# A change to a kernel

A Trainium2 kernel in Tile for eight cores. Each change is traced through the code before it is run; then its result is given, and at the end why.

## The inputs

From the reference program:

~~~python
D_MODEL = 1024
BATCH = 1
SEQ = 512
DEPTH = 1
DIFF_HEADS = 4
DIFF_HD = 64
DIFF_VD = 2 * DIFF_HD
DIFF_W = DIFF_HEADS * DIFF_VD
NSA_HEADS = 8
NSA_KV = 2
NSA_GQ = NSA_HEADS // NSA_KV
NSA_HD = 64
NSA_W = NSA_HEADS * NSA_HD
MIX_W = DIFF_W + NSA_W
CMP_LEN = 32
CMP_STRIDE = 16
CMP_HIDDEN = 256
SLC_BLOCK = 64
SLC_TOPK = 16
WINDOW = 512
Q_BLOCK = 128
SLC_Q_CHUNK = 64
N_BUCKETS = 32
MAX_DISTANCE = 128
N_BIAS_HEADS = DIFF_HEADS + NSA_HEADS
D_FF = -(-8 * D_MODEL // (3 * 256)) * 256
NSA_KV_W = NSA_KV * NSA_HD
N_IN = 3 * DIFF_HEADS * 2 * DIFF_HD + NSA_W + 6 * NSA_KV_W + 3 * NSA_HEADS
NEG = -1e30
EPS = 1e-6
kernel_name = "hymba_diff_nsa_block"
_drawn_inputs = setup_float32
def setup_float32(seed: int = 0) -> dict:
    key = jax.random.key(0)
    ks = jax.random.split(key, 24)
    f32 = jnp.float32
    nrm = lambda k, shape, s: (jax.random.normal(k, shape, f32) * s)
    gain = lambda k, shape: 1.0 + 0.05 * jax.random.normal(k, shape, f32)
    L = DEPTH
    return {
        "x": jax.random.normal(ks[0], (BATCH, SEQ, D_MODEL), f32),
        "norm1": gain(ks[1], (L, D_MODEL)),
        "w_in": nrm(ks[2], (L, D_MODEL, N_IN), D_MODEL ** -0.5),
        "lambda_q1": nrm(ks[3], (L, DIFF_HD), 0.1),
        "lambda_k1": nrm(ks[4], (L, DIFF_HD), 0.1),
        "lambda_q2": nrm(ks[5], (L, DIFF_HD), 0.1),
        "lambda_k2": nrm(ks[6], (L, DIFF_HD), 0.1),
        "diff_subln": gain(ks[7], (L, DIFF_VD)),
        "cmp_pos_k": nrm(ks[8], (L, CMP_LEN, NSA_HD), 0.5),
        "cmp_w1_k": nrm(ks[9], (L, CMP_LEN * NSA_HD, CMP_HIDDEN), (CMP_LEN * NSA_HD) ** -0.5),
        "cmp_w2_k": nrm(ks[10], (L, CMP_HIDDEN, NSA_HD), CMP_HIDDEN ** -0.5),
        "cmp_pos_v": nrm(ks[11], (L, CMP_LEN, NSA_HD), 0.5),
        "cmp_w1_v": nrm(ks[12], (L, CMP_LEN * NSA_HD, CMP_HIDDEN), (CMP_LEN * NSA_HD) ** -0.5),
        "cmp_w2_v": nrm(ks[13], (L, CMP_HIDDEN, NSA_HD), CMP_HIDDEN ** -0.5),
        "nsa_norm": gain(ks[14], (L, NSA_W)),
        "w_out": nrm(ks[15], (L, MIX_W, D_MODEL), MIX_W ** -0.5),
        "norm2": gain(ks[16], (L, D_MODEL)),
        "w_gate": nrm(ks[17], (L, D_MODEL, D_FF), D_MODEL ** -0.5),
        "w_up": nrm(ks[18], (L, D_MODEL, D_FF), D_MODEL ** -0.5),
        "w_down": nrm(ks[19], (L, D_FF, D_MODEL), D_FF ** -0.5),
        "rel_bias": nrm(ks[20], (N_BUCKETS, N_BIAS_HEADS), 0.5),
        "final_norm": gain(ks[21], (D_MODEL,)),
    }
def setup_float32(seed=0):
    import zlib
    import numpy as np
    out = dict(_drawn_inputs(seed))
    spreads = {}
    factors = {'lambda_q1': 4.361, 'lambda_k1': 3.167, 'lambda_q2': 8.0}
    for name, (base, spread) in spreads.items():
        noise = np.random.default_rng([zlib.crc32(name.encode()), seed]).standard_normal(out[name].shape)
        drawn = base * np.exp(spread * noise) if base else spread * noise
        out[name] = __import__('jax').numpy.asarray(drawn.astype(out[name].dtype))
    for name, factor in factors.items():
        out[name] = (out[name] * factor).astype(out[name].dtype)
    return out
def setup_inputs():
    return {k: jnp.asarray(v).astype(jnp.bfloat16) for k, v in setup_float32(0).items()}
~~~

## The kernel

This version passes the check below.

~~~python
import math
from contextlib import ExitStack
import ml_dtypes
import numpy as np
import concourse.bass as bass
from concourse.masks import make_identity
from concourse import mybir
AF = mybir.ActivationFunctionType
ALU = mybir.AluOpType
AX = mybir.AxisListType
BF = mybir.dt.bfloat16
F32 = mybir.dt.float32
C8 = ("core_a", "core_b", "hbm")
RG = [list(range(8))]
NEG = -1e30
EPS = 1e-6
def input_shard_spec():
    return {
        "cmp_w1_k": (None, None, C8),
        "cmp_w1_v": (None, None, C8),
        "w_gate": (None, None, C8),
        "w_up": (None, None, C8),
        "w_down": (None, C8, None),
    }
def _bucket(d):
    if d < 16:
        return d
    return min(31, 16 + int(math.log(d / 16) / math.log(8) * 16))
def _tables():
    eye = np.eye(128, dtype=np.float32)
    anti = eye[::-1].copy()
    t = np.arange(512).reshape(4, 128).T
    n = np.arange(32)
    ok = (n[None, None, :] * 16 + 31 <= t[:, :, None]) & (n < 31)
    cmask = np.where(ok, 0.0, NEG).astype(np.float32)
    has = (t >= 31).astype(np.float32)
    hot = np.zeros((128, 384), np.float32)
    for m in range(383):
        d = 255 - m
        if d < 0:
            hot[32, m] = NEG
        else:
            hot[_bucket(d), m] += 1.0
            hot[31, m] -= 1.0
    sel = np.zeros((128, 2, 32), np.float32)
    for p in range(128):
        for b in range(2):
            sel[p, b, b * 16 + p % 16] = 1.0
    selx = np.zeros((128, 2, 2, 32), np.float32)
    for hf in range(2):
        for bp in range(2):
            for m in range(32):
                selx[hf * 64 + bp * 32 + m, bp, hf, m] = 1.0
    cst = np.concatenate([anti, sel.reshape(128, 64), selx.reshape(128, 128), cmask.reshape(128, 128), has], axis=1)
    per = np.zeros((8, 128, 68), np.float32)
    for c in range(8):
        g = c // 4
        for d in range(64):
            per[c, g * 64 + d, d] = 1.0
        per[c, g * 64:(g + 1) * 64, 64] = 0.125
        per[c, :, 65] = 1.0 - (c % 2)
        per[c, :, 66] = -float(c % 2)
    i = np.arange(128)
    pair = np.concatenate([
        (i[:, None] % 64 == i[None, :64]),
        (i[:, None] % 32 == i[None, :] % 32),
        (i[:, None] % 64 == i[None, :] % 64) & (i[:, None] < 64),
        (i[:, None] % 64 == i[None, :] % 64),
    ], axis=1).astype(np.float32)
    b = ml_dtypes.bfloat16
    return hot[:33].astype(b), cst.astype(b), per.astype(b), pair
def kernel(tc, ins, outs):
    nc = tc.nc
    out = outs[0]
    hot_np, cst_np, per_np, pair_np = _tables()
    hot_d = nc.inline_tensor(hot_np, name="c_hot")
    cst_d = nc.inline_tensor(cst_np, name="c_cst")
    per_d = nc.inline_tensor(per_np, name="c_per")
    pair_d = nc.inline_tensor(pair_np, name="c_pair")
    PE, DVE, ACT, POOL, SP = nc.tensor, nc.vector, nc.scalar, nc.gpsimd, nc.sync
    with ExitStack() as es:
        sb = es.enter_context(tc.sbuf_pool(name="sb", bufs=1))
        wk = es.enter_context(tc.sbuf_pool(name="wk", bufs=3))
        pmm = es.enter_context(tc.psum_pool(name="pmm", bufs=4))
        ptp = es.enter_context(tc.psum_pool(name="ptp", bufs=2))
        po = es.enter_context(tc.psum_pool(name="po", bufs=2))
        dp = es.enter_context(tc.tile_pool(name="dr", bufs=1, space=bass.MemoryType.DRAM))
        kvT = sb.tile([128, 6, 512], BF, name="kvT")
        gall = sb.tile([64, 8, 64], BF, name="gall")
        dall = sb.tile([64, 8, 128], BF, name="dall")
        nall = sb.tile([64, 8, 64], BF, name="nall")
        hall = [sb.tile([128, 8, 4, 64], BF, name=f"hall{i}") for i in range(2)]
        rball = sb.tile([128, 8, 64], F32, name="rball")
        dr = [sb.tile([128, 2, 1024], BF, name=f"drr{z}") for z in range(2)]
        yall = [sb.tile([128, 2, 1024], BF, name=f"yall{z}") for z in range(2)]
        shared = [kvT, gall, dall, nall, hall[0], hall[1], rball, dr[0], dr[1], yall[0], yall[1]]
        ces = ExitStack()
        cc = ces.enter_context(tc.collective(replica_groups=RG, shared_outs=[t[:] for t in shared], sems=len(shared)))
        sem_of = {id(t): cc.sems[i] for i, t in enumerate(shared)}
        total = {}
        def send(dst_tile, dst, src, done=True, **kw):
            key = id(dst_tile)
            inc = cc.remote_dma_broadcast_einops(dst, src, remote_sem=sem_of[key], **kw)
            total[key] = total.get(key, 0) + inc
            if done:
                cc.wait_inc(sem_of[key], total[key], acquire=[dst_tile[:]])
        es.enter_context(tc.manual_schedule())
        xt = sb.tile([128, 4, 1024], BF, name="xt")
        xv = ins["x"][0].rearrange("(b p) d -> p b d", p=128)
        grow = sb.tile([8, 128], BF, name="grow")
        hot = sb.tile([33, 384], BF, name="hot_t")
        tab = sb.tile([33, 2], BF, name="tab")
        DVE.memset(tab[:], 1.0)
        ident = sb.tile([128, 128], BF, name="ident")
        make_identity(nc, ident[:])
        identf = sb.tile([128, 128], F32, name="identf")
        make_identity(nc, identf[:])
        nhalf = sb.tile([128, 64], F32, name="nhalf")
        DVE.memset(nhalf[:], -0.5)
        def filler(n, src, cols):
            scr = ptp.tile([128, 512], F32, name="tp")
            for _ in range(n):
                PE.matmul(scr[:, 0:cols], lhsT=ident[:], rhs=src[:, 0:cols], start=True, stop=True)
        SP.dma_start(out=xt[:, 0], in_=xv[:, 0])
        SP.dma_start(out=grow[:], in_=ins["norm1"][0].rearrange("(j p) -> j p", p=128))
        SP.dma_start(out=xt[:, 1], in_=xv[:, 1])
        SP.dma_start(out=hot[:], in_=hot_d[:, :])
        SP.dma_start(out=xt[:, 2], in_=xv[:, 2])
        SP.dma_start(out=xt[:, 3], in_=xv[:, 3])
        pid = SP.partition_id()
        w3 = ins["w_in"][0].rearrange("(a p) d -> p a d", p=128)
        SP.dma_start(out=tab[0:32, 0:1], in_=ins["rel_bias"][:, bass.ds(pid + 4, 1)])
        SP.dma_start(out=tab[0:32, 1:2], in_=ins["rel_bias"][:, bass.ds(pid // 2, 1)])
        wA = sb.tile([128, 8, 6, 16], BF, name="wA")
        srcA = w3[:, :, 2048:2816].rearrange("p a (u s) -> p a u s", u=6)[:, :, :, bass.ds(pid * 16, 16)]
        for u in range(6):
            SP.dma_start(out=wA[:, :, u], in_=srcA[:, :, u])
        wB = sb.tile([128, 8, 128], BF, name="wB")
        SP.dma_start(out=wB[:, :, 0:64], in_=w3[:, :, bass.ds(pid * 64, 64)])
        SP.dma_start(out=wB[:, :, 64:128], in_=w3[:, :, bass.ds(pid * 64 + 512, 64)])
        fs = sb.tile([2, 384], BF, name="fs")
        fd = dp.tile([2, 384], BF, name="fd")
        wV = sb.tile([128, 8, 131], BF, name="wV")
        wC = sb.tile([128, 8, 64], BF, name="wC")
        per = sb.tile([128, 68], BF, name="per")
        cst = sb.tile([128, 452], BF, name="cst")
        anti = cst[:, 0:128]
        sel = cst[:, 128:192].rearrange("p (b m) -> p b m", b=2)
        selx = cst[:, 192:320].rearrange("p (b h m) -> p b h m", b=2, h=2)
        cmask = cst[:, 320:448].rearrange("p (b n) -> p b n", b=4)
        hascmp = cst[:, 448:452]
        selg = per[:, 0:64]
        def rsqrt(dst, ss, n, scale, cols):
            tmp = wk.tile([128, 8], F32, name="rs_tmp")
            DVE.tensor_scalar(tmp[0:n, 0:cols], ss, scale, EPS, op0=ALU.mult, op1=ALU.add)
            POOL.tensor_tensor(dst, tmp[0:n, 0:cols], nhalf[0:n, 0:cols], op=ALU.pow)
        hT = sb.tile([128, 8, 512], BF, name="hT")
        ss1 = sb.tile([128, 4], F32, name="ss1")
        rs1 = sb.tile([128, 4], F32, name="rs1")
        g1f = sb.tile([128, 8], F32, name="g1f")
        tps = [[pmm.tile([128, 4, 256], BF, name="mm") for _ in range(2)] for _ in range(2)]
        filler(10, ident, 128)
        for b in range(4):
            for j in range(8):
                PE.transpose(tps[b // 2][j // 4][:, j % 4, (b % 2) * 128:(b % 2) * 128 + 128],
                             xt[:, b, j * 128:(j + 1) * 128], ident[:])
            if b == 0:
                pgn = ptp.tile([128, 8], BF, name="tp")
                PE.transpose(pgn[:], grow[:], ident[0:8, 0:8])
                DVE.tensor_copy(g1f[:], pgn[:])
            if b == 1:
                filler(1, xt[:, 0], 512)
            junk = wk.tile([128, 1024], BF, name="junk")
            ACT.activation(junk[:], xt[:, b], AF.Square, accum_out=ss1[:, b:b + 1])
            if b % 2:
                for j in range(8):
                    DVE.tensor_scalar(hT[:, j, (b // 2) * 256:(b // 2) * 256 + 256], tps[b // 2][j // 4][:, j % 4],
                                      g1f[:, j:j + 1], None, op0=ALU.mult)
                    if j == (1 if b == 1 else 5):
                        rsqrt(rs1[:, b - 1:b + 1], ss1[:, b - 1:b + 1], 128, 1.0 / 1024, 2)
        pF = ptp.tile([2, 384], F32, name="tp")
        PE.matmul(pF[:], lhsT=tab[:], rhs=hot[:], start=True, stop=True)
        ACT.copy(fs[:], pF[:])
        SP.dma_start(out=fd[:], in_=fs[:])
        SP.dma_start(out=wV[:, :, 0:128], in_=w3[:, :, bass.ds((pid // 2) * 128 + 1024, 128)])
        SP.dma_start(out=wV[:, :, 128:131], in_=w3[:, :, bass.ds(pid * 3 + 2816, 3)])
        SP.dma_start(out=wC[:], in_=w3[:, :, bass.ds(pid * 64 + 1536, 64)])
        SP.dma_start(out=per[:], in_=per_d[bass.ds(pid, 1), :, :].rearrange("o p c -> (o p) c"))
        SP.dma_start(out=cst[:], in_=cst_d[:, :])
        T3 = sb.tile([128, 2, 256], BF, name="T3")
        fa = fd[:]
        for i in (1, 0):
            SP.dma_start(out=T3[:, i, :],
                         in_=bass.AP(tensor=fa.tensor, offset=fa.offset + i * 384, ap=[[1, 128], [1, 256]]))
        w1 = sb.tile([128, 2, 16, 32], BF, name="w1")
        SP.dma_start(out=w1[:, 0], in_=ins["cmp_w1_k"][0].rearrange("(j p) d -> p j d", p=128))
        SP.dma_start(out=w1[:, 1], in_=ins["cmp_w1_v"][0].rearrange("(j p) d -> p j d", p=128))
        pos = sb.tile([32, 2, 64], BF, name="pos")
        SP.dma_start(out=pos[:, 0, :], in_=ins["cmp_pos_k"][0])
        SP.dma_start(out=pos[:, 1, :], in_=ins["cmp_pos_v"][0])
        grow2 = sb.tile([13, 128], BF, name="grow2")
        gains = sb.tile([128, 13], F32, name="gains")
        SP.dma_start(out=grow2[0:8], in_=ins["norm2"][0].rearrange("(j p) -> j p", p=128))
        SP.dma_start(out=grow2[8:12], in_=ins["nsa_norm"][0].rearrange("(j p) -> j p", p=128))
        SP.dma_start(out=grow2[12:13], in_=ins["diff_subln"][0:1, :])
        lamv = sb.tile([128, 4, 64], BF, name="lamv")
        for i, nm in enumerate(["lambda_q1", "lambda_k1", "lambda_q2", "lambda_k2"]):
            SP.dma_start(out=lamv[:, i, :], in_=ins[nm][0:1, :].to_broadcast([128, 64]))
        w2 = sb.tile([64, 8, 64], BF, name="w2")
        SP.dma_start(out=w2[0:32], in_=ins["cmp_w2_k"][0].rearrange("(r p) d -> p r d", p=32))
        SP.dma_start(out=w2[32:64], in_=ins["cmp_w2_v"][0].rearrange("(r p) d -> p r d", p=32))
        wo = sb.tile([128, 8, 1024], BF, name="wo")
        wos = ins["w_out"][0].rearrange("(j p) d -> p j d", p=128)
        wg = sb.tile([128, 8, 352], BF, name="wg")
        wgs = ins["w_gate"][0].rearrange("(j p) d -> p j d", p=128)
        wu = sb.tile([128, 8, 352], BF, name="wu")
        wus = ins["w_up"][0].rearrange("(j p) d -> p j d", p=128)
        wd = sb.tile([128, 3, 1024], BF, name="wd")
        wds = ins["w_down"][0, 0:256].rearrange("(k p) d -> p k d", p=128)
        xo = sb.tile([128, 512], BF, name="xo")
        pairm = sb.tile([128, 448], F32, name="pairm")
        gf = sb.tile([128, 256], BF, name="gf")
        big = [(wo[:, 2 * z:2 * z + 2], wos[:, 2 * z:2 * z + 2]) for z in range(4)]
        for z in range(2):
            big.append((wg[:, 4 * z:4 * z + 4], wgs[:, 4 * z:4 * z + 4]))
            big.append((wu[:, 4 * z:4 * z + 4], wus[:, 4 * z:4 * z + 4]))
        big += [(wd[:, 0], wds[:, 0]), (wd[:, 1], wds[:, 1]), (wd[0:96, 2], ins["w_down"][0, 256:352])]
        def prefetch(n=1):
            for _ in range(n):
                dst, src = big.pop(0)
                ix = (slice(0, 1),) + (0,) * (len(dst.shape) - 2) + (slice(0, 1),)
                DVE.memset(dst[ix], 0.0)
                SP.dma_start(out=dst, in_=src)
        def early_big(n):
            for _ in range(n):
                dst, src = big.pop(0)
                SP.dma_start(out=dst, in_=src)
        early_big(2)
        def late_small():
            xs = ins["x"][0].rearrange("(b s p) (h c) -> s h b p c", b=4, p=16, h=2)
            for h in range(2):
                SP.dma_start(out=xo[64 * h:64 * h + 64], in_=xs[bass.ds(pid, 1), h])
            SP.dma_start(out=pairm[:], in_=pair_d[:, :])
            for q in range(4):
                SP.dma_start(
                    out=gf[32 * q:32 * q + 32],
                    in_=ins["final_norm"][q * 256:(q + 1) * 256].rearrange("(o c) -> o c", o=1).to_broadcast([32, 256]),
                )
        perf = sb.tile([128, 4], F32, name="perf")
        filler(2, xt[:, 1], 512)
        pRB = ptp.tile([128, 512], F32, name="tp")
        for b in range(4):
            PE.matmul(pRB[:, b * 128:(b + 1) * 128], lhsT=rs1[:, b:b + 1].to_broadcast([128, 128]),
                      rhs=identf[:], start=True, stop=True)
        RB = sb.tile([128, 512], F32, name="RB")
        ACT.copy(RB[:], pRB[:])
        pA = pmm.tile([128, 512], F32, name="mm")
        for j in range(8):
            PE.matmul(pA[0:96], lhsT=wA[:, j].rearrange("p u s -> p (u s)"), rhs=hT[:, j, :],
                      start=(j == 0), stop=(j == 7))
        kvm = sb.tile([96, 512], BF, name="kvm")
        DVE.tensor_mul(kvm[:], pA[0:96], RB[0:96])
        send(kvT, kvT[:], kvm[:], repeat="R (u p) c -> S (R p) u c", sizes={"p": 16})
        pB = pmm.tile([128, 512], F32, name="mm")
        for j in range(8):
            PE.matmul(pB[:], lhsT=wB[:, j, :], rhs=hT[:, j, :], start=(j == 0), stop=(j == 7))
        dqT = sb.tile([64, 512], BF, name="dqT")
        dkT = sb.tile([64, 512], BF, name="dkT")
        DVE.scalar_tensor_tensor(dqT[:], pB[0:64], 0.125, RB[0:64], op0=ALU.mult, op1=ALU.mult)
        DVE.tensor_mul(dkT[:], pB[64:128], RB[64:128])
        vaug = sb.tile([128, 4, 129], BF, name="vaug")
        gates = sb.tile([128, 4, 3], F32, name="gates")
        DVE.memset(vaug[:, :, 128:129], 1.0)
        vn = sb.tile([128, 2, 4, 65], BF, name="vn")
        DVE.memset(vn[:, :, :, 64:65], 1.0)
        kcp = sb.tile([128, 2, 2, 272], BF, name="kcp")
        DVE.memset(kcp[:, :, :, 256:272], 0.0)
        def projV(z):
            pV = pmm.tile([128, 2, 131], F32, name="mm")
            for i in range(2):
                b = 2 * z + i
                for j in range(8):
                    PE.matmul(pV[:, i, :], lhsT=hT[:, j, b * 128:(b + 1) * 128], rhs=wV[:, j, :],
                              start=(j == 0), stop=(j == 7))
            for i in range(2):
                b = 2 * z + i
                ACT.activation(vaug[:, b, 0:128], pV[:, i, 0:128], AF.Copy, scale=rs1[:, b:b + 1])
                DVE.tensor_scalar(gates[:, b, :], pV[:, i, 128:131], rs1[:, b:b + 1], None, op0=ALU.mult)
            if z == 1:
                ACT.activation(gates[:], gates[:], AF.Tanh, scale=0.5)
        nqT = sb.tile([128, 512], BF, name="nqT")
        pCs = []
        def projC(part):
            if part == 0:
                pCs.append(pmm.tile([128, 512], F32, name="mm"))
            pC = pCs[0]
            for j in range(4 * part, 4 * part + 4):
                for z in range(2):
                    PE.matmul(pC[64 * z:64 * z + 64], lhsT=wC[:, j, :], rhs=hT[:, j, :], start=(j == 0), stop=(j == 7))
            if part == 1:
                DVE.tensor_copy(perf[:], per[:, 64:68])
                DVE.scalar_tensor_tensor(nqT[:], pC[:], perf[:, 0:1], RB[:], op0=ALU.mult, op1=ALU.mult)
                DVE.tensor_scalar(gates[:], gates[:], 0.5, 0.5, op0=ALU.mult, op1=ALU.add)
        lj = sb.tile([128, 64], F32, name="lj")
        ls = sb.tile([128, 4], F32, name="ls")
        coef = ls[:, 3:4]
        def lam_a():
            for i in range(2):
                DVE.scalar_tensor_tensor(lj[:], lamv[:, 2 * i, :], 1.0, lamv[:, 2 * i + 1, :], op0=ALU.mult,
                                         op1=ALU.mult, accum_out=ls[:, i:i + 1])
            ACT.activation(ls[:, 0:2], ls[:, 0:2], AF.Exp)
        def lam_b():
            DVE.tensor_sub(ls[:, 2:3], ls[:, 0:1], ls[:, 1:2])
            DVE.tensor_scalar(ls[:, 2:3], ls[:, 2:3], 0.2, perf[:, 2:3], op0=ALU.add, op1=ALU.mult)
            DVE.tensor_add(ls[:, 3:4], ls[:, 2:3], perf[:, 1:2])
        blocks = [("d", q) for q in range(4)] + [("s", q) for q in range(4)] + [("w", q) for q in (3, 2, 1, 0)]
        st = {}
        Od = [None, None]
        On = {}
        dout = sb.tile([128, 4, 128], BF, name="dout")
        acc = sb.tile([128, 4, 64], F32, name="acc")
        nout = sb.tile([128, 4, 64], BF, name="nout")
        def do_S(i):
            m, qi = blocks[i]
            qT, kT, ti = (dqT, dkT[:], 1) if m == "d" else (nqT, kvT[:, 2 if m == "s" else 4, :], 0)
            kl = (qi + 1) * 128
            S = pmm.tile([128, 512], F32, name="mm")
            PE.matmul(S[:, 0:kl], lhsT=qT[:, qi * 128:kl], rhs=kT[:, 0:kl], start=True, stop=False)
            lo = max(0, qi - 1) * 128
            w = kl - lo
            PE.matmul(S[:, lo:kl], lhsT=anti, rhs=T3[:, ti, 256 - w:256], start=False, stop=True)
            nm = wk.tile([128, 1], F32, name="nm")
            DVE.tensor_reduce(out=nm[:], in_=S[:, 0:kl], axis=AX.X, op=ALU.max, negate=True)
            st[i] = (S, nm)
        def do_exp(i):
            m, qi = blocks[i]
            kl = (qi + 1) * 128
            S, nm = st[i]
            P = wk.tile([128, 512], BF, name="P")
            ACT.activation(P[:, 0:kl], S[:, 0:kl], AF.Exp, bias=nm[:])
            st[i] = P
        def do_T(i):
            m, qi = blocks[i]
            kl = (qi + 1) * 128
            P = st[i]
            tp = ptp.tile([128, 512], BF, name="tp")
            for kj in range(qi + 1):
                PE.transpose(tp[:, kj * 128:(kj + 1) * 128], P[:, kj * 128:(kj + 1) * 128], ident[:])
            PT = wk.tile([128, 512], BF, name="PT")
            if qi == 3 or i == len(blocks) - 1:
                DVE.tensor_copy(PT[:, 0:kl], tp[:, 0:kl])
            else:
                ACT.copy(PT[:, 0:kl], tp[:, 0:kl])
            st[i] = PT
        def do_PV(i):
            m, qi = blocks[i]
            PT = st.pop(i)
            if m == "d":
                if qi % 2 == 0:
                    Od[qi // 2] = po.tile([128, 2, 129], F32, name="O")
                O, V, vw = Od[qi // 2][:, qi % 2, :], vaug, 129
            else:
                if m == "w" and qi == 0:
                    m = "w0"
                if m not in On:
                    On[m] = po.tile([128, 4, 65], F32, name="O")
                O, V, vw = On[m][:, qi, :], vn[:, 0 if m == "s" else 1], 65
            for kj in range(qi + 1):
                PE.matmul(O, lhsT=PT[:, kj * 128:(kj + 1) * 128], rhs=V[:, kj, 0:vw],
                          start=(kj == 0), stop=(kj == qi))
            if m == "s" and qi == 3:
                rc = wk.tile([128, 4], F32, name="rc4")
                DVE.reciprocal(rc[:], On["s"][:, :, 64])
                DVE.tensor_mul(rc[:], rc[:], gates[:, :, 1])
                DVE.tensor_mul(acc[:], On["s"][:, :, 0:64], rc[:].unsqueeze(2).to_broadcast([128, 4, 64]))
        def win_out(qs):
            O = On["w0" if qs[0] == 0 else "w"]
            lo, hi = qs[0], qs[-1] + 1
            rc = wk.tile([128, 4], F32, name="rcw")
            DVE.reciprocal(rc[:, lo:hi], O[:, lo:hi, 64])
            DVE.tensor_mul(rc[:, lo:hi], rc[:, lo:hi], gates[:, lo:hi, 2])
            for qi in qs:
                DVE.scalar_tensor_tensor(nout[:, qi, :], O[:, qi, 0:64], rc[:, qi:qi + 1], acc[:, qi, :],
                                         op0=ALU.mult, op1=ALU.add)
        gm = sb.tile([64, 64], BF, name="gm")
        cxs = {}
        def comp_copies():
            pp_ = ptp.tile([64, 2, 32], F32, name="tp")
            for i in range(2):
                PE.matmul(pp_[:, i, :], lhsT=pos[:, i, :], rhs=ident[0:32, 0:32], start=True, stop=True)
            ppv = pp_[:].rearrange("p i (j r) -> p i j r", r=2)
            for par in range(2):
                DVE.tensor_copy(kcp[par * 64:par * 64 + 64, :, 0, 256:272], ppv[:, :, :, par])
            n = 0
            for i in range(2):
                for g in range(2):
                    kv2 = kvT[g * 64:g * 64 + 64, i, :].rearrange("p (u r) -> p u r", r=2)
                    for par in range(2):
                        dst = kcp[par * 64:par * 64 + 64, i, g, 0:256]
                        if par == g:
                            POOL.tensor_copy(dst, kv2[:, :, par])
                        else:
                            DVE.tensor_copy(dst, kv2[:, :, par])
        def comp_mm():
            cps = po.tile([64, 2, 33], F32, name="O")
            for j in range(16):
                for i in range(2):
                    PE.matmul(cps[32 * i:32 * i + 32], lhsT=w1[:, i, j, :],
                              rhs=kcp[:, i, :, j:j + 257:8], start=(j == 0), stop=(j == 15))
            cb = sb.tile([64, 1], F32, name="cb")
            DVE.tensor_copy(cb[:], cps[:, 0, 32:33])
            cx = sb.tile([64, 2, 32], F32, name="cx")
            DVE.tensor_scalar(cx[:], cps[:, :, 0:32], cb[:], None, op0=ALU.add)
            cy = sb.tile([64, 2, 32], F32, name="cy")
            POOL.tensor_mul(cy[:], cx[:], cx[:])
            POOL.tensor_scalar(cy[:], cy[:], 0.044715, 1.0, op0=ALU.mult, op1=ALU.add)
            POOL.tensor_mul(cy[:], cy[:], cx[:])
            cxs["x"], cxs["y"] = cx, cy
        def comp_gelu():
            cx, cy = cxs["x"], cxs["y"]
            ACT.activation(cy[:], cy[:], AF.Tanh, scale=0.7978845608028654)
            POOL.tensor_scalar(cy[:], cy[:], 0.5, 0.5, op0=ALU.mult, op1=ALU.add)
            POOL.tensor_mul(gm[:], cy[:].rearrange("p g n -> p (g n)"), cx[:].rearrange("p g n -> p (g n)"))
            send(gall, gall[:], gm[:], repeat="R p f -> S p R f")
        def send_d():
            rc = wk.tile([128, 4], F32, name="rc")
            for z in range(2):
                DVE.reciprocal(rc[:, 2 * z:2 * z + 2], Od[z][:, :, 128])
            for k in range(4):
                DVE.tensor_scalar(dout[:, k, :], Od[k // 2][:, k % 2, 0:128], rc[:, k:k + 1], coef,
                                  op0=ALU.mult, op1=ALU.mult)
            send(dall, dall[:], dout[:], rearrange="R (S p) b c -> S (b p) R c", sizes={"p": 16})
        def make_vn():
            for i, u in enumerate((3, 5)):
                pv = ptp.tile([128, 4, 64], F32, name="tp")
                for b in range(4):
                    PE.matmul(pv[:, b, :], lhsT=kvT[:, u, b * 128:(b + 1) * 128], rhs=selg, start=True, stop=True)
                ACT.copy(vn[:, i, :, 0:64], pv[:])
        kvc = sb.tile([128, 2, 32], BF, name="kvc")
        vc = sb.tile([32, 64], BF, name="vc")
        Pc = sb.tile([128, 4, 32], BF, name="Pc")
        rcc = sb.tile([128, 4], F32, name="rcc")
        def cmp_a():
            for i in range(2):
                pk = ptp.tile([128, 32], F32, name="tp")
                for g in range(2):
                    for r in range(8):
                        PE.matmul(pk[64 * g:64 * g + 64], lhsT=w2[32 * i:32 * i + 32, r, :],
                                  rhs=gall[32 * i:32 * i + 32, r, 32 * g:32 * g + 32],
                                  start=(r == 0), stop=(r == 7))
                DVE.tensor_copy(kvc[:, i, :], pk[:])
        def cmp_b():
            Sc = ptp.tile([128, 4, 32], F32, name="tp")
            for b in range(4):
                PE.matmul(Sc[:, b, :], lhsT=nqT[:, b * 128:(b + 1) * 128], rhs=kvc[:, 0, :], start=True, stop=True)
            pvc = ptp.tile([32, 64], F32, name="tp")
            PE.matmul(pvc[:], lhsT=kvc[:, 1, :], rhs=selg, start=True, stop=True)
            sc = sb.tile([128, 4, 32], F32, name="sc")
            DVE.tensor_add(sc[:], Sc[:], cmask)
            ACT.copy(vc[:], pvc[:])
            mc = sb.tile([128, 4], F32, name="mc")
            DVE.tensor_reduce(out=mc[:], in_=sc[:], axis=AX.X, op=ALU.max)
            DVE.tensor_sub(sc[:], sc[:], mc[:].unsqueeze(2).to_broadcast([128, 4, 32]))
            cxs["sc"] = sc
        def cmp_c():
            ACT.activation(Pc[:], cxs["sc"][:], AF.Exp)
            DVE.tensor_reduce(out=rcc[:], in_=Pc[:], axis=AX.X, op=ALU.add)
            DVE.reciprocal(rcc[:], rcc[:])
            DVE.tensor_mul(rcc[:], rcc[:], gates[:, :, 0])
            DVE.tensor_mul(rcc[:], rcc[:], hascmp)
        def cmp_d():
            tpc = ptp.tile([32, 512], BF, name="tp")
            for b in range(4):
                PE.transpose(tpc[:, b * 128:(b + 1) * 128], Pc[:, b, :], ident[:])
            PcT = sb.tile([32, 512], BF, name="PcT")
            ACT.copy(PcT[:], tpc[:])
            cxs["PcT"] = PcT
        def cmp_e():
            PcT = cxs["PcT"]
            Oc = po.tile([128, 4, 64], F32, name="O")
            for b in range(4):
                PE.matmul(Oc[:, b, :], lhsT=PcT[:, b * 128:(b + 1) * 128], rhs=vc[:], start=True, stop=True)
            tcm = sb.tile([128, 4, 64], F32, name="tcm")
            DVE.tensor_mul(tcm[:], Oc[:], rcc[:].unsqueeze(2).to_broadcast([128, 4, 64]))
            POOL.tensor_add(acc[:], acc[:], tcm[:])
        gdf = sb.tile([128, 8], F32, name="gdf")
        oT = sb.tile([128, 8, 64], BF, name="oT")
        def mix_T(z, src):
            tpo = ptp.tile([128, 4, 64], BF, name="tp")
            for j in range(4):
                PE.transpose(tpo[:, j, :], src[:, j * 128:(j + 1) * 128], ident[0:64, 0:64])
            DVE.tensor_mul(oT[:, 4 * z:4 * z + 4, :], tpo[:],
                           gdf[:, 4 * z:4 * z + 4].unsqueeze(2).to_broadcast([128, 4, 64]))
        def mix_mm(z, px, c0, cw):
            for j in range(4 * z, 4 * z + 4):
                for hh in range(2):
                    PE.matmul(px[64 * hh:64 * hh + 64], lhsT=oT[:, j, :],
                              rhs=wo[:, j, hh * 512 + c0:hh * 512 + c0 + cw],
                              start=(j == 4 * z), stop=(j == 4 * z + 3))
        xd = sb.tile([128, 512], F32, name="xd")
        mix = sb.tile([64, 512], BF, name="mix")
        od = sb.tile([64, 4, 128], F32, name="od")
        def diff_a():
            pgn2 = ptp.tile([128, 13], BF, name="tp")
            PE.transpose(pgn2[:], grow2[:], ident[0:13, 0:13])
            DVE.tensor_copy(gains[:], pgn2[:])
            DVE.tensor_scalar(gdf[:, 0:4], gains[:, 12:13].to_broadcast([128, 4]), 0.8, None, op0=ALU.mult)
            DVE.tensor_copy(gdf[:, 4:8], gains[:, 8:12])
            DVE.tensor_add(od[:], dall[:, 0::2, :], dall[:, 1::2, :])
        def diff_b():
            ssd = sb.tile([64, 4], F32, name="ssd")
            jd = sb.tile([64, 128], F32, name="jd")
            for h in range(4):
                DVE.scalar_tensor_tensor(jd[:], od[:, h], 1.0, od[:, h], op0=ALU.mult, op1=ALU.mult,
                                         accum_out=ssd[:, h:h + 1])
            rsd = sb.tile([64, 4], F32, name="rsd")
            rsqrt(rsd[:], ssd[:], 64, 1.0 / 128, 4)
            POOL.tensor_mul(mix[:].rearrange("p (h v) -> p h v", h=4), od[:],
                            rsd[:].unsqueeze(2).to_broadcast([64, 4, 128]))
        def diff_c():
            mix_T(0, mix[:])
        projV(0)
        do_S(0)
        do_S(1)
        projV(1)
        do_exp(0)
        projC(0)
        after = {
            0: [lambda: projC(1), comp_copies, prefetch],
            1: [lam_a, prefetch],
            2: [comp_mm, lam_b, prefetch],
            3: [make_vn, comp_gelu, late_small],
            4: [send_d, prefetch],
            5: [prefetch],
            6: [prefetch],
            7: [cmp_a, prefetch],
            8: [cmp_b, prefetch, diff_a],
            9: [cmp_c, cmp_d, prefetch],
            10: [cmp_e, diff_b],
            11: [],
        }
        nb = len(blocks)
        for i in range(nb + 1):
            if i + 2 < nb:
                do_S(i + 2)
            if i + 1 < nb:
                do_exp(i + 1)
            if i < nb:
                do_T(i)
            if i >= 1:
                do_PV(i - 1)
            if i == nb - 1:
                win_out((1, 2, 3))
            for f in after.get(i, []):
                f()
        win_out((0,))
        send(nall, nall[:], nout[:], rearrange="R (S p) b c -> S (b p) R c", sizes={"p": 16})
        diff_c()
        pxd = pmm.tile([128, 512], F32, name="mm")
        mix_mm(0, pxd, 0, 512)
        DVE.tensor_add(xd[:], pxd[:], xo[:])
        filler(3, wo[:, 0], 512)
        ssn = sb.tile([64, 1], F32, name="ssn")
        jn = sb.tile([64, 512], F32, name="jn")
        nv = nall[:].rearrange("p r c -> p (r c)")
        mix_T(1, nv)
        filler(1, wo[:, 0], 384)
        ACT.activation(jn[:], nv, AF.Square, accum_out=ssn[:])
        pdup = po.tile([128, 1], F32, name="O")
        rsn = sb.tile([128, 1], F32, name="rsn")
        x2b = sb.tile([128, 512], BF, name="x2b")
        g2v = gains[:, 0:8].rearrange("p (a j) -> p j a", a=2)
        h2T = [sb.tile([128, 2, 2, 64], BF, name=f"h2T{i}") for i in range(2)]
        rb2 = sb.tile([128, 64], F32, name="rb2")
        pxn = [pmm.tile([128, 256], F32, name="mm") for _ in range(2)]
        for i in range(2):
            mix_mm(1, pxn[i], 256 * i, 256)
            if i == 0:
                PE.matmul(pdup[:], lhsT=pairm[0:64, 192:320], rhs=ssn[:], start=True, stop=True)
                rsqrt(rsn[:], pdup[:], 128, 1.0 / 512, 1)
        filler(1, wo[:, 0], 256)
        for i in range(2):
            cs = slice(256 * i, 256 * i + 256)
            DVE.scalar_tensor_tensor(x2b[:, cs], pxn[i][:], rsn[:], xd[:, cs], op0=ALU.mult, op1=ALU.add)
            tph = ptp.tile([128, 2, 2, 64], BF, name="tp")
            for j in range(2):
                PE.transpose(tph[:, j].rearrange("p a r -> p (a r)"),
                             x2b[:, i * 256 + j * 128:i * 256 + j * 128 + 128], ident[:])
            DVE.tensor_mul(h2T[i][:], tph[:], g2v[:, 2 * i:2 * i + 2].unsqueeze(3).to_broadcast([128, 2, 2, 64]))
            send(hall[i], hall[i][:].rearrange("p r k c -> p r (k c)"), h2T[i][:].rearrange("p j a c -> p (j a c)"),
                 repeat="R p f -> S p R f")
        filler(3, wo[:, 0], 512)
        ssr = sb.tile([128, 1], F32, name="ssr")
        jr = sb.tile([128, 512], F32, name="jr")
        ACT.activation(jr[:], x2b[:], AF.Square, accum_out=ssr[:])
        pq = po.tile([128, 1], F32, name="O")
        PE.matmul(pq[:], lhsT=pairm[:, 320:448], rhs=ssr[:], start=True, stop=True)
        filler(2, wo[:, 0], 512)
        rr2 = sb.tile([128, 1], F32, name="rr2")
        rsqrt(rr2[:], pq[:], 128, 1.0 / 1024, 1)
        pr = po.tile([128, 64], F32, name="O")
        PE.matmul(pr[:], lhsT=rr2[0:64].to_broadcast([64, 128]), rhs=pairm[0:64, 0:64], start=True, stop=True)
        filler(3, wo[:, 0], 512)
        DVE.tensor_copy(rb2[:], pr[:])
        send(rball, rball[:], rb2[:], repeat="R p f -> S p R f")
        RB2 = sb.tile([128, 512], F32, name="RB2")
        DVE.tensor_copy(RB2[:].rearrange("p (b r q) -> p b r q", b=4, r=8),
                        rball[:].rearrange("p r (b q) -> p b r q", b=4))
        ffT = sb.tile([128, 3, 512], BF, name="ffT")
        MW = (128, 128, 96)
        def ffn_mm(pt, w, m, half):
            for k in range(4):
                c = (k % 2) * 4 + 2 * half + k // 2
                PE.matmul(pt[0:MW[m]], lhsT=w[:, c, m * 128:m * 128 + MW[m]],
                          rhs=hall[half][:, :, k, :].rearrange("p r (b q) -> p b r q", b=4),
                          start=(half == 0 and k == 0), stop=(half == 1 and k == 3))
        for m in range(3):
            mw = MW[m]
            pool, nm = (pmm, "mm") if m < 2 else (po, "O")
            pg = pool.tile([128, 512], F32, name=nm)
            pu = pool.tile([128, 512], F32, name=nm)
            gs = wk.tile([128, 512], F32, name="gs")
            sg = wk.tile([128, 512], F32, name="sg")
            s2 = wk.tile([128, 512], F32, name="s2")
            if m == 0:
                for half in range(2):
                    ffn_mm(pg, wg, m, half)
                    ffn_mm(pu, wu, m, half)
            else:
                for half in range(2):
                    ffn_mm(pg, wg, m, half)
            DVE.tensor_mul(gs[0:mw], pg[0:mw], RB2[0:mw])
            ACT.activation(sg[0:mw], gs[0:mw], AF.Silu)
            DVE.tensor_mul(s2[0:mw], sg[0:mw], RB2[0:mw])
            if m > 0:
                for half in range(2):
                    ffn_mm(pu, wu, m, half)
            DVE.tensor_mul(ffT[0:mw, m, :], s2[0:mw], pu[0:mw])
        dn = [sb.tile([128, 2, 1024], BF, name=f"dn{z}") for z in range(2)]
        y = [sb.tile([128, 256], BF, name=f"y{z}") for z in range(2)]
        ov = out[0].rearrange("(b p) d -> p b d", p=128)
        def down(z):
            pds = [(i, hh, pmm.tile([128, 512], F32, name="mm")) for i in range(2) for hh in range(2)]
            for ks in (((0, 1), (2,)) if z == 0 else ((0, 1, 2),)):
                for (i, hh, pd) in pds:
                    b = 2 * z + i
                    for k in ks:
                        kw = MW[k]
                        PE.matmul(pd[:], lhsT=ffT[0:kw, k, b * 128:(b + 1) * 128],
                                  rhs=wd[0:kw, k, hh * 512:(hh + 1) * 512], start=(k == 0), stop=(k == 2))
            for (i, hh, pd) in pds:
                if hh == 0:
                    DVE.tensor_copy(dn[z][:, i, 0:512], pd[:])
                else:
                    ACT.copy(dn[z][:, i, 512:1024], pd[:])
                    send(dr[z], dr[z][:, i], dn[z][:, i], done=(i == 1),
                         rearrange="R (S p) c -> S (R p) c", sizes={"p": 16})
        def final(z):
            py = po.tile([128, 256], F32, name="O")
            for q in range(4):
                o = py[32 * q:32 * q + 32]
                PE.matmul(o, lhsT=selx[:, z, q // 2, :], rhs=x2b[:, (q % 2) * 256:(q % 2) * 256 + 256],
                          start=True, stop=False)
                for i in range(2):
                    PE.matmul(o, lhsT=sel[:, i, :], rhs=dr[z][:, i, q * 256:(q + 1) * 256],
                              start=False, stop=(i == 1))
            ss3 = sb.tile([128, 1], F32, name=f"ss3{z}")
            j3 = sb.tile([128, 256], F32, name=f"j3{z}")
            ACT.activation(j3[:], py[:], AF.Square, accum_out=ss3[:])
            p3 = ptp.tile([128, 1], F32, name="tp")
            PE.matmul(p3[:], lhsT=pairm[:, 64:192], rhs=ss3[:], start=True, stop=True)
            rr3 = sb.tile([128, 1], F32, name=f"rr3{z}")
            rsqrt(rr3[:], p3[:], 128, 1.0 / 1024, 1)
            DVE.scalar_tensor_tensor(y[z][:], py[:], rr3[:], gf[:], op0=ALU.mult, op1=ALU.mult)
            for q in range(4):
                send(yall[z], yall[z][:, :, q * 256:(q + 1) * 256], y[z][32 * q:32 * q + 32], done=(q == 3),
                     repeat="R (b p) f -> S (R p) b f", sizes={"p": 16})
        down(0)
        down(1)
        final(0)
        final(1)
        ces.close()
        for z in range(2):
            SP.dma_start(out=ov[:, 2 * z:2 * z + 2], in_=yall[z][:])
~~~

## The check

Each version is built for the chip and then run in the instruction-level simulator with its race detector on. The run must end, and the outputs must be finite and agree with the reference within bounds. A version can fail by a data race, a semaphore race, a deadlock, NaN or inf, wrong values, a read of memory that it has not written, or a refusal by the build. The simulator fills memory that was never written with NaN and refuses most reads of bytes that still belong to an earlier tile. Tile gives a tile its slot at its first write; tiles of one tag take their slots in the order in which the code first writes them, while other ready work may be reordered; a deadlock over slots is found when the kernel is built.

## Change 1, to the kernel above

~~~diff
--- before.py
+++ after.py
@@ -176,7 +176,7 @@
                 for j in range(8):
                     DVE.tensor_scalar(hT[:, j, (b // 2) * 256:(b // 2) * 256 + 256], tps[b // 2][j // 4][:, j % 4],
                                       g1f[:, j:j + 1], None, op0=ALU.mult)
-                    if j == (1 if b == 1 else 5):
+                    if j == 1:
                         rsqrt(rs1[:, b - 1:b + 1], ss1[:, b - 1:b + 1], 128, 1.0 / 1024, 2)
         pF = ptp.tile([2, 384], F32, name="tp")
         PE.matmul(pF[:], lhsT=tab[:], rhs=hot[:], start=True, stop=True)
@@ -193,22 +193,6 @@
             SP.dma_start(out=T3[:, i, :],
                          in_=bass.AP(tensor=fa.tensor, offset=fa.offset + i * 384, ap=[[1, 128], [1, 256]]))
         w1 = sb.tile([128, 2, 16, 32], BF, name="w1")
-        SP.dma_start(out=w1[:, 0], in_=ins["cmp_w1_k"][0].rearrange("(j p) d -> p j d", p=128))
-        SP.dma_start(out=w1[:, 1], in_=ins["cmp_w1_v"][0].rearrange("(j p) d -> p j d", p=128))
-        pos = sb.tile([32, 2, 64], BF, name="pos")
-        SP.dma_start(out=pos[:, 0, :], in_=ins["cmp_pos_k"][0])
-        SP.dma_start(out=pos[:, 1, :], in_=ins["cmp_pos_v"][0])
-        grow2 = sb.tile([13, 128], BF, name="grow2")
-        gains = sb.tile([128, 13], F32, name="gains")
-        SP.dma_start(out=grow2[0:8], in_=ins["norm2"][0].rearrange("(j p) -> j p", p=128))
-        SP.dma_start(out=grow2[8:12], in_=ins["nsa_norm"][0].rearrange("(j p) -> j p", p=128))
-        SP.dma_start(out=grow2[12:13], in_=ins["diff_subln"][0:1, :])
-        lamv = sb.tile([128, 4, 64], BF, name="lamv")
-        for i, nm in enumerate(["lambda_q1", "lambda_k1", "lambda_q2", "lambda_k2"]):
-            SP.dma_start(out=lamv[:, i, :], in_=ins[nm][0:1, :].to_broadcast([128, 64]))
-        w2 = sb.tile([64, 8, 64], BF, name="w2")
-        SP.dma_start(out=w2[0:32], in_=ins["cmp_w2_k"][0].rearrange("(r p) d -> p r d", p=32))
-        SP.dma_start(out=w2[32:64], in_=ins["cmp_w2_v"][0].rearrange("(r p) d -> p r d", p=32))
         wo = sb.tile([128, 8, 1024], BF, name="wo")
         wos = ins["w_out"][0].rearrange("(j p) d -> p j d", p=128)
         wg = sb.tile([128, 8, 352], BF, name="wg")
@@ -235,7 +219,6 @@
             for _ in range(n):
                 dst, src = big.pop(0)
                 SP.dma_start(out=dst, in_=src)
-        early_big(2)
         def late_small():
             xs = ins["x"][0].rearrange("(b s p) (h c) -> s h b p c", b=4, p=16, h=2)
             for h in range(2):
@@ -261,6 +244,24 @@
         kvm = sb.tile([96, 512], BF, name="kvm")
         DVE.tensor_mul(kvm[:], pA[0:96], RB[0:96])
         send(kvT, kvT[:], kvm[:], repeat="R (u p) c -> S (R p) u c", sizes={"p": 16})
+        DVE.memset(w1[0:1, 0, 0, 0:1], 0.0)
+        SP.dma_start(out=w1[:, 0], in_=ins["cmp_w1_k"][0].rearrange("(j p) d -> p j d", p=128))
+        SP.dma_start(out=w1[:, 1], in_=ins["cmp_w1_v"][0].rearrange("(j p) d -> p j d", p=128))
+        pos = sb.tile([32, 2, 64], BF, name="pos")
+        SP.dma_start(out=pos[:, 0, :], in_=ins["cmp_pos_k"][0])
+        SP.dma_start(out=pos[:, 1, :], in_=ins["cmp_pos_v"][0])
+        grow2 = sb.tile([13, 128], BF, name="grow2")
+        gains = sb.tile([128, 13], F32, name="gains")
+        SP.dma_start(out=grow2[0:8], in_=ins["norm2"][0].rearrange("(j p) -> j p", p=128))
+        SP.dma_start(out=grow2[8:12], in_=ins["nsa_norm"][0].rearrange("(j p) -> j p", p=128))
+        SP.dma_start(out=grow2[12:13], in_=ins["diff_subln"][0:1, :])
+        lamv = sb.tile([128, 4, 64], BF, name="lamv")
+        for i, nm in enumerate(["lambda_q1", "lambda_k1", "lambda_q2", "lambda_k2"]):
+            SP.dma_start(out=lamv[:, i, :], in_=ins[nm][0:1, :].to_broadcast([128, 64]))
+        w2 = sb.tile([64, 8, 64], BF, name="w2")
+        SP.dma_start(out=w2[0:32], in_=ins["cmp_w2_k"][0].rearrange("(r p) d -> p r d", p=32))
+        SP.dma_start(out=w2[32:64], in_=ins["cmp_w2_v"][0].rearrange("(r p) d -> p r d", p=32))
+        early_big(2)
         pB = pmm.tile([128, 512], F32, name="mm")
         for j in range(8):
             PE.matmul(pB[:], lhsT=wB[:, j, :], rhs=hT[:, j, :], start=(j == 0), stop=(j == 7))
@@ -426,38 +427,39 @@
             rc = wk.tile([128, 4], F32, name="rc")
             for z in range(2):
                 DVE.reciprocal(rc[:, 2 * z:2 * z + 2], Od[z][:, :, 128])
-            for k in range(4):
-                DVE.tensor_scalar(dout[:, k, :], Od[k // 2][:, k % 2, 0:128], rc[:, k:k + 1], coef,
-                                  op0=ALU.mult, op1=ALU.mult)
+            DVE.tensor_scalar(rc[:], rc[:], coef, None, op0=ALU.mult)
+            for z in range(2):
+                DVE.tensor_mul(dout[:, 2 * z:2 * z + 2, :], Od[z][:, :, 0:128],
+                               rc[:, 2 * z:2 * z + 2].unsqueeze(2).to_broadcast([128, 2, 128]))
             send(dall, dall[:], dout[:], rearrange="R (S p) b c -> S (b p) R c", sizes={"p": 16})
         def make_vn():
+            pv = pmm.tile([128, 2, 4, 64], F32, name="mm")
             for i, u in enumerate((3, 5)):
-                pv = ptp.tile([128, 4, 64], F32, name="tp")
                 for b in range(4):
-                    PE.matmul(pv[:, b, :], lhsT=kvT[:, u, b * 128:(b + 1) * 128], rhs=selg, start=True, stop=True)
-                ACT.copy(vn[:, i, :, 0:64], pv[:])
+                    PE.matmul(pv[:, i, b, :], lhsT=kvT[:, u, b * 128:(b + 1) * 128], rhs=selg, start=True, stop=True)
+            ACT.copy(vn[:, :, :, 0:64], pv[:])
         kvc = sb.tile([128, 2, 32], BF, name="kvc")
         vc = sb.tile([32, 64], BF, name="vc")
         Pc = sb.tile([128, 4, 32], BF, name="Pc")
         rcc = sb.tile([128, 4], F32, name="rcc")
         def cmp_a():
+            pk = pmm.tile([128, 2, 32], F32, name="mm")
             for i in range(2):
-                pk = ptp.tile([128, 32], F32, name="tp")
                 for g in range(2):
                     for r in range(8):
-                        PE.matmul(pk[64 * g:64 * g + 64], lhsT=w2[32 * i:32 * i + 32, r, :],
+                        PE.matmul(pk[64 * g:64 * g + 64, i, :], lhsT=w2[32 * i:32 * i + 32, r, :],
                                   rhs=gall[32 * i:32 * i + 32, r, 32 * g:32 * g + 32],
                                   start=(r == 0), stop=(r == 7))
-                DVE.tensor_copy(kvc[:, i, :], pk[:])
+            DVE.tensor_copy(kvc[:], pk[:])
         def cmp_b():
-            Sc = ptp.tile([128, 4, 32], F32, name="tp")
+            Sc = pmm.tile([128, 192], F32, name="mm")
             for b in range(4):
-                PE.matmul(Sc[:, b, :], lhsT=nqT[:, b * 128:(b + 1) * 128], rhs=kvc[:, 0, :], start=True, stop=True)
-            pvc = ptp.tile([32, 64], F32, name="tp")
-            PE.matmul(pvc[:], lhsT=kvc[:, 1, :], rhs=selg, start=True, stop=True)
+                PE.matmul(Sc[:, b * 32:b * 32 + 32], lhsT=nqT[:, b * 128:(b + 1) * 128], rhs=kvc[:, 0, :],
+                          start=True, stop=True)
+            PE.matmul(Sc[0:32, 128:192], lhsT=kvc[:, 1, :], rhs=selg, start=True, stop=True)
             sc = sb.tile([128, 4, 32], F32, name="sc")
-            DVE.tensor_add(sc[:], Sc[:], cmask)
-            ACT.copy(vc[:], pvc[:])
+            DVE.tensor_add(sc[:], Sc[:, 0:128].rearrange("p (b n) -> p b n", b=4), cmask)
+            DVE.tensor_copy(vc[:], Sc[0:32, 128:192])
             mc = sb.tile([128, 4], F32, name="mc")
             DVE.tensor_reduce(out=mc[:], in_=sc[:], axis=AX.X, op=ALU.max)
             DVE.tensor_sub(sc[:], sc[:], mc[:].unsqueeze(2).to_broadcast([128, 4, 32]))
@@ -469,7 +471,7 @@
             DVE.tensor_mul(rcc[:], rcc[:], gates[:, :, 0])
             DVE.tensor_mul(rcc[:], rcc[:], hascmp)
         def cmp_d():
-            tpc = ptp.tile([32, 512], BF, name="tp")
+            tpc = pmm.tile([32, 512], BF, name="mm")
             for b in range(4):
                 PE.transpose(tpc[:, b * 128:(b + 1) * 128], Pc[:, b, :], ident[:])
             PcT = sb.tile([32, 512], BF, name="PcT")
@@ -519,6 +521,10 @@
                             rsd[:].unsqueeze(2).to_broadcast([64, 4, 128]))
         def diff_c():
             mix_T(0, mix[:])
+        pxd = []
+        def diff_d():
+            pxd.append(pmm.tile([128, 512], F32, name="mm"))
+            mix_mm(0, pxd[0], 0, 512)
         projV(0)
         do_S(0)
         do_S(1)
@@ -526,18 +532,18 @@
         do_exp(0)
         projC(0)
         after = {
-            0: [lambda: projC(1), comp_copies, prefetch],
-            1: [lam_a, prefetch],
-            2: [comp_mm, lam_b, prefetch],
-            3: [make_vn, comp_gelu, late_small],
+            0: [lambda: projC(1), comp_copies],
+            1: [comp_mm, lam_a, prefetch],
+            2: [make_vn, comp_gelu, lam_b, prefetch],
+            3: [late_small],
             4: [send_d, prefetch],
-            5: [prefetch],
-            6: [prefetch],
-            7: [cmp_a, prefetch],
-            8: [cmp_b, prefetch, diff_a],
-            9: [cmp_c, cmp_d, prefetch],
-            10: [cmp_e, diff_b],
-            11: [],
+            5: [cmp_a, prefetch],
+            6: [cmp_b, prefetch],
+            7: [cmp_c, diff_a, prefetch],
+            8: [cmp_d, diff_b, prefetch],
+            9: [cmp_e, prefetch],
+            10: [prefetch, diff_c],
+            11: [diff_d],
         }
         nb = len(blocks)
         for i in range(nb + 1):
@@ -555,11 +561,8 @@
                 f()
         win_out((0,))
         send(nall, nall[:], nout[:], rearrange="R (S p) b c -> S (b p) R c", sizes={"p": 16})
-        diff_c()
-        pxd = pmm.tile([128, 512], F32, name="mm")
-        mix_mm(0, pxd, 0, 512)
-        DVE.tensor_add(xd[:], pxd[:], xo[:])
-        filler(3, wo[:, 0], 512)
+        DVE.tensor_add(xd[:], pxd[0][:], xo[:])
+        filler(2, wo[:, 0], 512)
         ssn = sb.tile([64, 1], F32, name="ssn")
         jn = sb.tile([64, 512], F32, name="jn")
         nv = nall[:].rearrange("p r c -> p (r c)")
~~~

### Trace

1. The diff in order.
   - Hunk 1: the second `rsqrt(rs1...)` is emitted at `j == 1`. It touches `ss1`, `rs1` and wk tag `rs_tmp`.
   - Hunks 2 to 4: the loads of `w1`, `pos`, `grow2`, `lamv`, `w2` and the call `early_big(2)` move behind the `kvT` send, after a new `DVE.memset(w1[0:1, 0, 0, 0:1], 0.0)`.
   - Hunk 5: `send_d` scales `rc` by `coef`, then does two broadcast multiplies. `make_vn`, `cmp_a` and `cmp_b` each use one PSUM tile of tag `mm` in place of several of tag `tp`.
   - Hunk 6: `tpc` moves to tag `mm`.
   - Hunks 7 and 8: `diff_d` is new and fills `pxd[0]`; the `after` table is rearranged.
   - Hunk 9: the tail drops `diff_c`, the local `pxd` and one filler matmul.

2. `rsqrt`. Does it read unwritten sums? For b=3 it reads `ss1[:, 2:4]`. The `ACT.activation(... accum_out=ss1[:, b:b + 1])` lines for b=2 and b=3 both precede the j loop. Data dependence orders POOL and DVE behind ACT, and nothing ACT does there needs a later instruction. This closes.

3. Moved loads. Does any use come before its name or bytes? `pos` is first used in `comp_copies` (i=0), `w1` in `comp_mm` (i=1), `lamv` in `lam_a` (i=1), `w2` in `cmp_a` (i=5) and `grow2` in `diff_a` (i=7). All are called after the loads, and `gains` is allocated there too. The memset writes one bf16 element of SBUF, and the following `SP.dma_start(out=w1[:, 0], ...)` overwrites it behind a write-after-write dependence. That memset follows `kvm` on DVE, which needs only `pA` and `RB`. The earlier SP stores and loads `fd` and `T3` precede it, so there is no cycle.

4. Prefetch count. `big` has 4 + 4 + 3 = 11 entries. `early_big(2)` takes two. The new table has `prefetch` at 1, 2, 4, 5, 6, 7, 8, 9 and 10, which is nine. Nothing pops an empty list and every weight is loaded. `diff_d` reads `wo[:, 0:4]`, which the two `early_big` entries write. This closes.

5. Slots of tag `mm` (four banks). The order after `tps` (1 to 4) is pA 5, pB 6, pV0 7, S0 8, S1 9, pV1 10, pC 11, S2 12, S3 13, S4 14, pv 15, S5 16.
   - S2 needs pV1's slot or S0's: `projV(1)` and `do_exp(0)` were emitted earlier. S3 follows `do_exp(1)`. pv (i=2) reuses pC, whose last read is in `projC(1)` (i=0). S5 (i=3) reuses S2, read by `do_exp(2)` at i=1.
   - Middle trip i=5: S7 is written, S6 is read, then pk is written and read. Only S7 stays open at the end of the trip.
   - Last trip i=11: pxd is written, with no S open. The add after the loop reads it before the two `pxn` tiles and their successors need more slots. Every release is emitted before the write that needs it, so no slot cycle is formed.

6. Slots of tag `O` (two banks). Od[0] at i=1, cps at i=1, Od[1] at i=3, On["s"] at i=5, On["w"] at i=9, Oc at i=9, then "w0" at i=12. cps is read inside `comp_mm`; Od is read in `send_d` at i=4; On["s"] is read in `do_PV(7)` at i=8, before Oc. "w0" follows `win_out((1,2,3))` at i=11. This closes.

7. Rearranged calls. `coef` is made by `lam_b` (i=2) and read by `send_d` (i=4). `perf` comes from `projC(1)` (i=0). `gall` is sent at i=2 and read at i=5; `dall` is sent at i=4 and read at i=7. `acc` is written at i=8, added to at i=9 and read at i=11. `vn` is written at i=2 and first read by `do_PV(4)` at i=5. `mix` is written at i=8 and transposed at i=10. Each semaphore keeps its own send and total. All closes.

8. `make_vn`. `pv` holds 2*4*64 = 512 fp32, or 2048 bytes, exactly one bank. Every matmul is a complete group over 128 rows with `start=True`; a later start clears only bits, and the Trainium skill's PSUM page states that data outside the output stays. ACT reads 2x4x64 into `vn[:, :, :, 0:64]`, the same shape. This closes.

9. `cmp_b`. Scores take columns 0 to 127 and the values take rows 0 to 31 of columns 128 to 191. Both contract 128 partitions, so every matmul uses the full row span. `vc` reads only the 32 written rows. DVE may read PSUM and write SBUF bf16. This closes.

10. `cmp_a`: do the merged groups destroy each other? For i=0 the groups g=0 and g=1 run r=0..7 into columns 0 to 31; then i=1 runs into columns 32 to 63. Each group ends before the next start on its quadrants, so the sums are intact as far as written-bits go.

11. `cmp_a` again: which rows of the array do the operands use? `lhsT=w2[32 * i:32 * i + 32, r, :]` and `rhs=gall[32 * i:32 * i + 32, ...]` start at partition 0 for i=0 and 32 for i=1, with K=32. The Trainium skill's TensorE page says that the row position follows the operands' start partition, so these are different row tiles. Before, `pk = ptp.tile(...)` stood inside the i loop, so the two row tiles wrote two live-separate banks. Now `pk = pmm.tile([128, 2, 32], F32, name="mm")` is 256 bytes per partition in one bank, and `pk[64 * g:64 * g + 64, i, :]` puts both row tiles in it.
    - The pair i=0, g=0 and i=1, g=0 writes quadrants 0 and 1 of one bank; the pair at g=1 writes quadrants 2 and 3.
    - The Trainium skill's PSUM page, "PSUM bank collisions", says that different row tiles cannot access one bank at the same time, that software must synchronize them, and that such writes to one bank and quadrant raise the collision error.
    - Does anything order them? No DVE or ACT access of `pk` falls between; the one `DVE.tensor_copy(kvc[:], pk[:])` follows both. Tile gives two TensorE instructions queue order only, which it declares insufficient across row tiles. No full-array matmul is emitted between i=0 and i=1 either.

12. Does timing save it? Same-quadrant writes of the two row tiles are separated by eight matmuls of the other g, and the TensorE page has matmuls starting and ending in program order. An actual overlap in one quadrant is thus unlikely. The adjacent pair, i=0, g=1, r=7 and i=1, g=0, r=0, shares the bank but not the quadrant. A detector that follows ordering edges and treats row tiles as unordered reports this; one that trusts queue order does not. The finding stays open in that respect.

13. Remaining places. `tpc` is bf16 [32, 512], 1 KiB, with unit-step even transposes. `send_d` multiplies PSUM by an SBUF broadcast, one PSUM input. `mix_mm` in `diff_d` contracts 128 rows. `pxd` is a list read once as `pxd[0][:]`. No further fault is found.

14. Weighing. Dataflow, slots, counts and shapes all close. The one rule left broken is two row tiles in the single `pk` bank with no wait between them, met at i=5. The forecast is a PSUM bank conflict reported as a race, with a substantial chance that program order on TensorE is accepted and the version passes.

Verdict before the run: it fails with a data race (chance of passing: 42 in 100).

### Result

The version failed with a data race.

~~~text
concourse.bass_interp.WorkerRaceCondition: Worker process crashed during simulation: 1 (exit code 1), 2 (exit code 1), 3 (exit code 1), 4 (exit code 1), 5 (exit code 1), 7 (exit code 1), 8 (exit code 1)
Worker 1 raised bass_rust.PsumBankConflict: PSUM bank conflict (core 0): PE WRITE(mm_615) and the earlier PE WRITE(mm_615) both use PSUM bank 0, partitions 0-31, and nothing orders them: the earlier instruction is PE instruction #406 and engine PE is only synchronized with PE instructions through #380. PSUM collision: two Tensor Engine matmuls from different row tiles (stationary operands at SBUF partitions 0 and 32, tiling mode 32x64) write the same PSUM bank quadrant (partitions 0-63 and 0-63) without ordering. The PE array runs different row tiles of one tiling mode concurrently; on trn2 th [cut]
Prior Instruction I-623 :  PE Matmult out=[dt.float32@mm_615_set:[[64, 64], [1, 32]]] in=[dt.bfloat16@gall_112_set+448:[[512, 32], [1, 32]], dt.bfloat16@w2_316_set+448:[[512, 32], [1, 64]]] start_tensor_calc=False stop_tensor_calc=True tile_size=(32, 64) tile_position=(0, 0) ldweights=False  layer=timed_kernel
Current Instruction I-632 :  PE Matmult out=[dt.float32@mm_615_set+32:[[64, 64], [1, 32]]] in=[dt.bfloat16@gall_112_set+16384:[[512, 32], [1, 32]], dt.bfloat16@w2_316_set+16384:[[512, 32], [1, 64]]] start_tensor_calc=True stop_tensor_calc=False tile_size=(32, 64) tile_position=(32, 0) ldweights=False  layer=timed_kernel
Prior Instruction Traceback:
File "kernel.py", line 561, in kernel
f()
File "kernel.py", line 450, in cmp_a
PE.matmul(pk[64 * g:64 * g + 64, i, :], lhsT=w2[32 * i:32 * i + 32, r, :],
Current Instruction Traceback:
File
~~~

## Trying a fix

Step 11 found it: `I-623` (i=0, g=0, r=7; tile position (0, 0)) and `I-632` (i=1, g=0, r=0; position (32, 0)) write the shared `pk` bank, unordered. The repair gives each `i` its own bank; tag `mm` keeps the move off `tp`. The message is cut.

~~~diff
--- before.py
+++ after.py
@@ -444,12 +444,12 @@
         rcc = sb.tile([128, 4], F32, name="rcc")
         def cmp_a():
-            pk = pmm.tile([128, 2, 32], F32, name="mm")
             for i in range(2):
+                pk = pmm.tile([128, 32], F32, name="mm")
                 for g in range(2):
                     for r in range(8):
-                        PE.matmul(pk[64 * g:64 * g + 64, i, :], lhsT=w2[32 * i:32 * i + 32, r, :],
+                        PE.matmul(pk[64 * g:64 * g + 64], lhsT=w2[32 * i:32 * i + 32, r, :],
                                   rhs=gall[32 * i:32 * i + 32, r, 32 * g:32 * g + 32],
                                   start=(r == 0), stop=(r == 7))
-            DVE.tensor_copy(kvc[:], pk[:])
+                DVE.tensor_copy(kvc[:, i, :], pk[:])
         def cmp_b():
             Sc = pmm.tile([128, 192], F32, name="mm")
~~~

Each `i` now fills its own live tile, so row tiles 0 and 32 never share a bank, and each tile's copy orders any reuse. Tag `mm` gains one tile: at i=5 `S7` and two `pk` tiles are open, three of four slots. Later writes `S8`, `Sc`, `S9` and `S10` follow earlier emitted reads, so no slot cycle forms. The other merged tiles contract all 128 rows. A later fault hidden behind this stop remains the chief risk. Chance of passing: 88 in 100.

The patched version passed the check.

The pass confirms that one PSUM tile per `i` removes the conflict and that the extra `mm` tile fits; the patched version was not run on a chip. The patch cures the fault and adds no wait between the two row tiles. It gives up the single `pk` tile and the single copy into `kvc` in `cmp_a`, and keeps the move from tag `tp` to `mm`. The code shows no other place to mend.

## Why change 1 failed

The deciding rule is on the Trainium skill's PSUM page: different row tiles may not access one bank at the same time, and software must order them. Before the change, `pk = ptp.tile([128, 32], F32, name="tp")` inside the `i` loop kept them in two banks. On a chip, that page measures a collision error or wrong sums when such writes overlap; whether these two would overlap was not run.

The trace in hindsight. The forecast was right, and step 11 decided it. One slip is in step 5: it calls i=11 the last trip, but `range(nb + 1)` runs to i=12, as step 6 has it; that trip writes no `mm` tile, so the conclusion stands. Recounted: the `mm` order in step 5, nine prefetches after two early ones, 2048 bytes for `pv`, and the eight matmuls that step 12 puts between same-quadrant writes all hold. Step 12 left open whether the detector accepts queue order; the message settles that it does not, and it reports a same-quadrant pair, not the adjacent one. Step 10 spoke only of written-bits and claimed no more. The patched version passed, so no second fault that the check can see lay behind the first.

To carry over. When PSUM tiles of separate matmul groups are merged into one, compare the start partitions of the groups' stationary operands: groups of one tiling mode at different row positions that write the same quadrant need separate banks, or a wait or an explicit drain between them, even with disjoint columns and one engine.
